# PSUM banks and waits for turning expert outputs back to rows in the closing trip of the MoE item loop

A Trainium2 kernel in raw Bass, reviewed for correctness before it was run.

## The reference

~~~python
import math
import jax, jax.numpy as jnp
from jax import lax
import numpy as np
D_MODEL = 1024
BATCH = 1
SEQ = 1024
DEPTH = 1
MEM_LEN = 256
CONV_CH = D_MODEL // 4
CONV_K = 3
DIFF_HEADS = 4
DIFF_QK_DIM = D_MODEL // 16
DIFF_V_DIM = 2 * DIFF_QK_DIM
MEM_HEADS = 4
MEM_HEAD_DIM = D_MODEL // 16
DIFF_QK_TOTAL = DIFF_HEADS * 2 * DIFF_QK_DIM
DIFF_V_TOTAL = DIFF_HEADS * DIFF_V_DIM
MEM_TOTAL = MEM_HEADS * MEM_HEAD_DIM
IN_WIDTH = 3 * CONV_CH + 2 * DIFF_QK_TOTAL + DIFF_V_TOTAL + MEM_TOTAL
MIX_WIDTH = CONV_CH + DIFF_V_TOTAL + MEM_TOTAL
IN_SPLITS = (CONV_CH, 2 * CONV_CH, 3 * CONV_CH,
             3 * CONV_CH + DIFF_QK_TOTAL,
             3 * CONV_CH + 2 * DIFF_QK_TOTAL,
             3 * CONV_CH + 2 * DIFF_QK_TOTAL + DIFF_V_TOTAL)
N_BUCKETS = 32
MAX_DISTANCE = 128
Q_BLOCK = 128
N_EXPERTS = 32
TOP_K = 4
D_EXPERT = D_MODEL
SWIGLU_ALPHA = 1.702
SWIGLU_LIMIT = 7.0
EXPERT_BLOCK = 128
EPS = 1e-5
NEG = -1e30
kernel_name = "hymba_conv_diffattn_mem_moe_block"
def rmsnorm(x, g):
    xf = x.astype(jnp.float32)
    y = xf * lax.rsqrt(jnp.mean(xf * xf, axis=-1, keepdims=True) + EPS)
    return (y * g.astype(jnp.float32)).astype(x.dtype)
def causal_short_conv(u, w):
    rhs = w[:, None, :].astype(u.dtype)
    return lax.conv_general_dilated(
        u, rhs, window_strides=(1,), padding=[(CONV_K - 1, 0)],
        dimension_numbers=("NWC", "WIO", "NWC"), feature_group_count=u.shape[-1])
def t5_bucket(n):
    max_exact = N_BUCKETS // 2
    nf = jnp.maximum(n, 1).astype(jnp.float32)
    large = max_exact + (jnp.log(nf / max_exact) / math.log(MAX_DISTANCE / max_exact)
                         * (N_BUCKETS - max_exact)).astype(jnp.int32)
    large = jnp.minimum(large, N_BUCKETS - 1)
    return jnp.where(n < max_exact, n, large)
def diff_attention(q, k, v, lam, rel_bias):
    S = q.shape[1]
    scale = DIFF_QK_DIM ** -0.5
    outs = []
    for i in range(S // Q_BLOCK):
        q0 = i * Q_BLOCK
        kv_len = q0 + Q_BLOCK
        qb = q[:, q0:kv_len]
        kb = k[:, :kv_len]
        vb = v[:, :kv_len]
        s = jnp.einsum("bqhcd,bkhcd->bhcqk", qb, kb).astype(jnp.float32) * scale
        q_pos = q0 + jnp.arange(Q_BLOCK, dtype=jnp.int32)
        k_pos = jnp.arange(kv_len, dtype=jnp.int32)
        dist = q_pos[:, None] - k_pos[None, :]
        bias = jnp.transpose(rel_bias[t5_bucket(jnp.maximum(dist, 0))], (2, 0, 1)).astype(jnp.float32)
        s = jnp.where((dist >= 0)[None, None, None], s + bias[None, :, None], NEG)
        p = jax.nn.softmax(s, axis=-1)
        p_diff = p[:, :, 0] - lam * p[:, :, 1]
        outs.append(jnp.einsum("bhqk,bkhd->bqhd", p_diff.astype(vb.dtype), vb))
    return jnp.concatenate(outs, axis=1)
def memory_attention(qm, mem_h, w_mem_kv):
    B, M, _ = mem_h.shape
    kv = mem_h @ w_mem_kv
    km, vm = jnp.split(kv, 2, axis=-1)
    km = km.reshape(B, M, MEM_HEADS, MEM_HEAD_DIM)
    vm = vm.reshape(B, M, MEM_HEADS, MEM_HEAD_DIM)
    s = jnp.einsum("bshd,bmhd->bhsm", qm, km).astype(jnp.float32) * (MEM_HEAD_DIM ** -0.5)
    p = jax.nn.softmax(s, axis=-1)
    return jnp.einsum("bhsm,bmhd->bshd", p.astype(vm.dtype), vm)
def moe_ffn(h, router_w, router_b, w_gate_up, b_gate_up, w_down, b_down):
    T, D = h.shape
    logits = (h @ router_w).astype(jnp.float32) + router_b.astype(jnp.float32)
    top_logit, top_idx = lax.top_k(logits, TOP_K)
    gates = jax.nn.softmax(top_logit, axis=-1)
    n_slots = T * TOP_K
    flat_e = top_idx.reshape(-1).astype(jnp.int32)
    flat_tok = jnp.repeat(jnp.arange(T, dtype=jnp.int32), TOP_K)
    flat_g = gates.reshape(-1)
    order = jnp.argsort(flat_e)
    sorted_e = flat_e[order]
    counts = jnp.bincount(flat_e, length=N_EXPERTS).astype(jnp.int32)
    padded = (counts + EXPERT_BLOCK - 1) // EXPERT_BLOCK * EXPERT_BLOCK
    start = jnp.cumsum(counts) - counts
    pad_end = jnp.cumsum(padded)
    pad_start = pad_end - padded
    dest = pad_start[sorted_e] + jnp.arange(n_slots, dtype=jnp.int32) - start[sorted_e]
    n_blocks = -(-n_slots // EXPERT_BLOCK) + N_EXPERTS
    n_pad = n_blocks * EXPERT_BLOCK
    tok_buf = jnp.full((n_pad,), T, jnp.int32).at[dest].set(flat_tok[order])
    gate_buf = jnp.zeros((n_pad,), jnp.float32).at[dest].set(flat_g[order])
    block_e = jnp.searchsorted(pad_end, jnp.arange(n_blocks, dtype=jnp.int32) * EXPERT_BLOCK, side="right")
    block_e = jnp.minimum(block_e, N_EXPERTS - 1).astype(jnp.int32)
    h_pad = jnp.concatenate([h, jnp.zeros((1, D), h.dtype)], axis=0)
    def expert_block(args):
        tok, g, e = args
        xb = h_pad[tok]
        gu = xb @ w_gate_up[e] + b_gate_up[e]
        gate, up = jnp.split(gu, 2, axis=-1)
        gate = jnp.minimum(gate, SWIGLU_LIMIT)
        up = jnp.clip(up, -SWIGLU_LIMIT, SWIGLU_LIMIT)
        act = (up + 1.0) * (gate * jax.nn.sigmoid(SWIGLU_ALPHA * gate))
        y = act @ w_down[e] + b_down[e]
        return y * g[:, None].astype(y.dtype)
    yb = lax.map(expert_block, (tok_buf.reshape(n_blocks, EXPERT_BLOCK),
                                gate_buf.reshape(n_blocks, EXPERT_BLOCK), block_e))
    out = jax.ops.segment_sum(yb.reshape(n_pad, D), tok_buf, num_segments=T + 1)
    return out[:T]
def setup_inputs(seed: int = 0) -> dict:
    key = jax.random.key(seed)
    ks = jax.random.split(key, 20)
    f32 = jnp.float32
    L, D = DEPTH, D_MODEL
    nrm = lambda k, shape, s: jax.random.normal(k, shape, f32) * s
    gain = lambda k, shape: 1.0 + 0.01 * jax.random.normal(k, shape, f32)
    return {
        "x": jax.random.normal(ks[0], (BATCH, SEQ, D), f32),
        "mem": jax.random.normal(ks[1], (BATCH, MEM_LEN, D), f32),
        "rel_bias": nrm(ks[2], (N_BUCKETS, DIFF_HEADS), 0.5),
        "attn_norm_g": gain(ks[3], (L, D)),
        "w_mix_in": nrm(ks[4], (L, D, IN_WIDTH), D ** -0.5),
        "conv_w": nrm(ks[5], (L, CONV_K, CONV_CH), CONV_K ** -0.5),
        "lambda_qk": nrm(ks[6], (L, 4, DIFF_QK_DIM), 0.1),
        "diff_subln_g": gain(ks[7], (L, DIFF_V_DIM)),
        "mem_norm_g": gain(ks[8], (L, D)),
        "w_mem_kv": nrm(ks[9], (L, D, 2 * MEM_TOTAL), D ** -0.5),
        "w_mix_out": nrm(ks[10], (L, MIX_WIDTH, D), MIX_WIDTH ** -0.5),
        "ffn_norm_g": gain(ks[11], (L, D)),
        "router_w": nrm(ks[12], (L, D, N_EXPERTS), D ** -0.5),
        "router_b": nrm(ks[13], (L, N_EXPERTS), 0.01),
        "w_gate_up": nrm(ks[14], (L, N_EXPERTS, D, 2 * D_EXPERT), D ** -0.5),
        "b_gate_up": nrm(ks[15], (L, N_EXPERTS, 2 * D_EXPERT), 0.01),
        "w_down": nrm(ks[16], (L, N_EXPERTS, D_EXPERT, D), D_EXPERT ** -0.5),
        "b_down": nrm(ks[17], (L, N_EXPERTS, D), 0.01),
        "final_norm_g": gain(ks[18], (D,)),
    }
def reference(x, mem, rel_bias, attn_norm_g, w_mix_in, conv_w, lambda_qk, diff_subln_g,
              mem_norm_g, w_mem_kv, w_mix_out, ffn_norm_g, router_w, router_b,
              w_gate_up, b_gate_up, w_down, b_down, final_norm_g):
    B, S, D = x.shape
    for l in range(DEPTH):
        lam_init = 0.8 - 0.6 * math.exp(-0.3 * l)
        h = rmsnorm(x, attn_norm_g[l])
        proj = h @ w_mix_in[l]
        u, g_b, g_c, q, k, v, qm = jnp.split(proj, IN_SPLITS, axis=-1)
        y_conv = g_b * causal_short_conv(g_c * u, conv_w[l])
        lq = lambda_qk[l].astype(jnp.float32)
        lam = jnp.exp(jnp.sum(lq[0] * lq[1])) - jnp.exp(jnp.sum(lq[2] * lq[3])) + lam_init
        q = q.reshape(B, S, DIFF_HEADS, 2, DIFF_QK_DIM)
        k = k.reshape(B, S, DIFF_HEADS, 2, DIFF_QK_DIM)
        v = v.reshape(B, S, DIFF_HEADS, DIFF_V_DIM)
        o = diff_attention(q, k, v, lam, rel_bias)
        o = rmsnorm(o, diff_subln_g[l]) * (1.0 - lam_init)
        y_diff = o.reshape(B, S, DIFF_V_TOTAL).astype(x.dtype)
        mem_h = rmsnorm(mem, mem_norm_g[l])
        y_mem = memory_attention(qm.reshape(B, S, MEM_HEADS, MEM_HEAD_DIM), mem_h, w_mem_kv[l])
        y_mem = y_mem.reshape(B, S, MEM_TOTAL)
        mix = jnp.concatenate([y_conv, y_diff, y_mem], axis=-1)
        x = x + mix @ w_mix_out[l]
        h = rmsnorm(x, ffn_norm_g[l]).reshape(B * S, D)
        x = x + moe_ffn(h, router_w[l], router_b[l], w_gate_up[l], b_gate_up[l],
                        w_down[l], b_down[l]).reshape(B, S, D)
    return rmsnorm(x, final_norm_g)
_drawn_inputs = setup_inputs
def setup_inputs(seed=0):
    import zlib
    import numpy as np
    out = dict(_drawn_inputs(seed))
    spreads = {}
    factors = {'diff_subln_g': 19.639,
     'mem_norm_g': 23.475,
     'b_gate_up': 34.859,
     'b_down': 118.953,
     'final_norm_g': 193.134,
     'ffn_norm_g': 5.739,
     'router_b': 19.197}
    for name, (base, spread) in spreads.items():
        noise = np.random.default_rng([zlib.crc32(name.encode()), seed]).standard_normal(out[name].shape)
        drawn = base * np.exp(spread * noise) if base else spread * noise
        out[name] = __import__('jax').numpy.asarray(drawn.astype(out[name].dtype))
    for name, factor in factors.items():
        out[name] = (out[name] * factor).astype(out[name].dtype)
    return out
~~~

## The kernel before

This version passed the check below.

Parts that the change does not touch are left out, as marked.

~~~python
import math
from contextlib import ExitStack
import numpy as np
import concourse.bass as bass
from concourse import mybir
f32 = mybir.dt.float32
f32r = mybir.dt.float32r
bf16 = mybir.dt.bfloat16
i32 = mybir.dt.int32
u32 = mybir.dt.uint32
ALU = mybir.AluOpType
ACT = mybir.ActivationFunctionType
AX = mybir.AxisListType
P = 128
D = 1024
S = 1024
KD = D // P
NT = S // P
HALF = 512
MEM = 256
HEADS = 4
QK = 64
VD = 128
UW = 256
EXPERTS = 32
TOPK = 4
BUCKETS = 32
MAX_DISTANCE = 128
EPS = 1e-5
NEG = -1e30
LAM_INIT = 0.8 - 0.6 * math.exp(-0.3 * 0)
ALPHA = 1.702
LIMIT = 7.0
SCALE = QK ** -0.5
SLOTS = 12
PHASE1_SLOTS = 4
GU_UNITS = 8
CAP = 384
BLOCKS = CAP // P
MAX_ITEMS = EXPERTS + S * TOPK // CAP
SIZES = [128, 144, 160, 176, 192, 224, 256, 288, 320, 352, 384]
LIST = EXPERTS * S
LIST_PAD = P
ROWS = S + P
LINE = S + P
# ... lines 46 to 53 left out
def hymba_kernel(nc, a, out):
    ctx = ExitStack()
    with ctx:
        def sb(name, shape, dt=f32):
            return ctx.enter_context(nc.sbuf_tensor(name, shape, dt))
        def sem(name):
            return ctx.enter_context(nc.semaphore(name))
        line_d = nc.dram_tensor("bias_line", (HEADS, LINE), f32, kind="Internal").ap()
        h_d = nc.dram_tensor("normed_rows", (ROWS, D), f32, kind="Internal").ap()
        acc_d = nc.dram_tensor("residual_rows", (ROWS, D), f32, kind="Internal").ap()
        list_d = nc.dram_tensor("expert_lists", (LIST + LIST_PAD, 2), f32, kind="Internal").ap()
        with ExitStack() as early_ctx:
            def early_sb(name, shape):
                return early_ctx.enter_context(nc.sbuf_tensor(name, shape, f32r))
# ... lines 68 to 196 left out
        ps = ctx.enter_context(nc.psum_tensor("ps", [P, 8, 512], f32))
# ... lines 198 to 232 left out
        for u in range(10):
# ... lines 234 to 239 left out
            if u in (7, 8):
                groups += [(u, "v", t, 0) for t in range(0, NT, 2)]
            else:
                groups += [(u, "t", m, half) for half in range(2) for m in range(2)]
        groups += [(10, "km", 0, 0), (11, "vm", 0, 0)]
        groups += [(-1, "rev", n // 2, n % 2) for n in range(2 * HEADS)]
        wide = {0: conv_u, 1: conv_b, 2: conv_c, 9: qmT}
        def group_dest(g):
            u, kind, x, half = groups[g]
            if kind == "v":
                return v_rows[:, x:x + 2, UW * (u - 7):UW * (u - 7) + UW]
            if kind == "line":
                return line[:, 512 * x:512 * x + 512]
            if kind == "rev":
                return master[:, x, HALF * half:HALF * half + HALF]
            if kind == "mem":
                return memT[:, x:x + 2, :]
            if kind == "bgu":
                return bguT[:, :, :].rearrange("p e m -> p (e m)")
            if kind == "bdn":
                return bdnT[:, :, :].rearrange("p e m -> p (e m)")
            if kind == "km":
                return kmT
            if kind == "vm":
                return vm
            if u in wide:
                return wide[u][:, x, HALF * half:HALF * half + HALF]
            to, first = (qT, 3) if u < 5 else (kT, 5)
            return to[:, 2 * (u - first) + x, HALF * half:HALF * half + HALF]
        def group_source(g):
            bank = ps[:, g % 8, :]
            kind = groups[g][1]
            if kind in ("v", "km", "vm", "mem"):
                return bank.rearrange("p (a n) -> p a n", a=2)
            return {"line": bank[0:HEADS, :], "bdn": bank[:, 0:256]}.get(kind, bank)
        NG = len(groups)
        first_of = {kind: min(g for g in range(NG) if groups[g][1] == kind) for kind in ("line", "bgu", "rev")}
        last_of = [max(g for g in range(NG) if groups[g][0] == u) for u in range(12)]
        conv_ready = max(g for g in range(NG) if groups[g][0] in (0, 1, 2))
        def for_size(eng, kind, body, low=0, high=len(SIZES) + 1):
            if high - low == 1:
                body(SIZES[low] if low < len(SIZES) else 0)
                return
            mid = (low + high) // 2
            with eng.If(kind < mid + 1):
                for_size(eng, kind, body, low, mid)
            with eng.Else():
                for_size(eng, kind, body, mid, high)
        DOT_LINKS = 14
        CONV_LINKS = DOT_LINKS + 11
        block = ctx.enter_context(nc.Block())
        @block.sync
        def _(sp):
            x_v = a["x"][0]
            mem_v = a["mem"][0]
            def load_x(t):
                src = x_v[P * t:P * t + P, :] if t < NT else mem_v[P * (t - NT):P * (t - NT) + P, :]
                sp.dma_start(x_tile(t), src).then_inc(s_x[t], 16)
            def load_unit(n):
                if n >= PHASE1_SLOTS:
                    sp.wait_ge(s["proj_done"], last_of[n - PHASE1_SLOTS] + 1)
                sp.dma_start(slot(n % PHASE1_SLOTS), units[n]).then_inc(s_w[n % PHASE1_SLOTS], 16)
            load_x(0)
            for n, name in enumerate(("attn_norm_g", "mem_norm_g")):
# ... lines 304 to 374 left out
            with sp.Fori(0, MAX_ITEMS) as k:
                here = sp.value_load(table[2:3, bass.ds(k + 2, 1)], min_val=0, max_val=CAP + 1)
                with sp.If(here > 0):
                    e = sp.value_load(table[0:1, bass.ds(k + 2, 1)], min_val=0, max_val=EXPERTS - 1)
                    for u in range(SLOTS):
                        if u < GU_UNITS:
                            sp.wait_ge(s["gate_ready"] if u % 2 == 0 else s["up_ready"], k * 8 + (2 * (u // 2) + 2))
                        else:
                            sp.wait_ge(s["down_ready"], k * 8 + (2 * (u - GU_UNITS) + 2))
# ... lines 384 to 400 left out
        def _(pool):
            pool.memset(ident[:, :], 0.0).then_inc(s["pool_chain"], 1)
            pool.wait_ge(s["pool_chain"], 1)
            pool.affine_select(out=ident[:, :], in_=ident[:, :], compare_op=ALU.not_equal, fill=1.0, base=0,
# ... lines 405 to 431 left out
            for i in range(NT):
# ... lines 433 to 435 left out
                for c in range(TOPK):
                    pool.indirect_dma_start(
                        list_d[:, :], bass.IndirectOffsetOnAxis(ap=dest_i[:, i, c:c + 1], axis=0),
                        pay[:, i, c, :], None).then_inc(s["listed"], 16)
            pool.wait_ge(s["listed"], 16 * NT * TOPK)
            pool.wait_ge(s["xn_out0"], 16 * NT // 2)
# ... lines 442 to 446 left out
            def gather(entry):
                size = pool.value_load(table[2:3, entry], min_val=0, max_val=CAP + 1)
                for b in range(BLOCKS):
# ... lines 450 to 453 left out
                    with pool.Else():
                        pool.dma_start(nothing[0:1, 2 * b, :], ident[0:1, 0:16]).then_inc(s_gather[b], 16)
            for b in range(BLOCKS):
                pool.dma_start(nothing[0:1, 2 * b + 1, :], ident[0:1, 0:16]).then_inc(s_scatter[b], 16)
            load_list(slice(0, CAP))
            pool.wait_ge(s["idx_in"], 16)
# ... lines 460 to 465 left out
            with pool.Fori(0, MAX_ITEMS + 1) as it:
# ... lines 467 to 478 left out
                with pool.If(size_last > 0):
                    for b in range(BLOCKS):
                        with pool.If(size_last > P * b + 1):
                            pool.wait_ge(s_yact[b], it + 1)
                            pool.wait_ge(s_ydve[b], it + 1)
                            if b > 0:
                                pool.wait_ge(s_scatter[b - 1], it * 16 + 16)
                            pool.sem_inc(s["pool_waited"], 1)
                            pool.indirect_dma_start(
                                acc_d[:, :], bass.IndirectOffsetOnAxis(ap=idx_last.bitcast(i32)[:, b, 0:1], axis=0),
                                y_rows[:, b, :], None, compute_op=ALU.add).then_inc(s_scatter[b], 16)
                        with pool.Else():
                            pool.dma_start(nothing[0:1, 2 * b + 1, :], ident[0:1, 0:16]).then_inc(s_scatter[b], 16)
                    for b in range(BLOCKS):
                        pool.wait_ge(s_scatter[b], it * 16 + 16)
# ... lines 494 to 496 left out
                with pool.If(size_now > 0):
                    pool.tensor_copy(idx_last[:, :, :], idx_now[:, :, :]).then_inc(s["pool_chain"], 1)
                    pool.wait_ge(s["pool_chain"], it + 15)
                    pool.sem_inc(s["pool_waited"], 1)
                    pool.tensor_copy(idx_now[:, :, :], idx_next[:, :, :]).then_inc(s["idx_moved"], 1)
        @block.tensor
        def _(pe):
# ... lines 504 to 506 left out
            pe.wait_ge(s["vecs_in"], 48)
            pe.transpose(ps[:, 0, 0:22], vecs[:, :], ident[0:22, 0:22]).then_inc(s["vecT_ps"], 1)
            for t in range(NT):
                pe.wait_ge(s["x_normed"], t + 1)
# ... lines 511 to 518 left out
            for g in range(NG):
# ... lines 520 to 533 left out
                if g >= 8:
                    pe.wait_ge(s["proj_act"] if g % 2 == 0 else s["proj_dve"], g // 2 - 3)
                w = slot(u % PHASE1_SLOTS)
                bank = ps[:, g % 8, :]
# ... lines 538 to 609 left out
            NU = NT * HEADS
# ... lines 611 to 654 left out
            for i in range(NT + 2):
                if i < NT:
# ... lines 657 to 659 left out
                    mhi, mlo = mix_parts(i)
                    for half in range(2):
                        for q in (2 * half, 2 * half + 1):
                            whi = w_out_hi(q).rearrange("p (k c) -> p k c", k=KD)
                            wlo = w_lo(12 + q).rearrange("p (k c) -> p k c", k=KD)
                            to = ps[:, 2 * (i % 2) + half, UW * (q % 2):UW * (q % 2) + UW]
                            for k in range(KD):
                                mm(to, mhi[:, k, :], whi[:, k, :], k == 0, False)
# ... lines 668 to 670 left out
                if 1 <= i <= NT:
# ... lines 672 to 678 left out
                    for k in range(KD):
                        last = pe.transpose(ps[:, 5 + k // 4, P * (k % 4):P * (k % 4) + P], wk[:, 2 + j % 2, P * k:P * k + P], ident[:, :])
                    last.then_inc(s["e_hT"], 1)
                if i + 2 < NT:
# ... lines 683 to 692 left out
                if i >= 2:
                    j = i - 2
                    pe.wait_ge(s["e_chosen"], j + 1)
                    if j >= 1:
                        pe.wait_ge(s["e_rank_read"], j)
                    for b in range(j + 1):
                        last = mm(ps[:, 5, 0:EXPERTS], (tri if b == j else ones_b)[:, :], chosen_b[:, b, :], b == 0, b == j)
                    last.then_inc(s["e_rank"], 1)
            pe.wait_ge(s["e_rank_read"], NT)
            for b in range(NT):
                last = mm(ps[:, 5, 0:EXPERTS], ones_b[:, :], chosen_b[:, b, :], b == 0, b == NT - 1)
            last.then_inc(s["e_rank"], 1)
            pe.wait_ge(s["tab_f"], 1)
            pe.transpose(ps[0:4, 4, 0:64], table_f[:, :], ident[0:64, 0:64]).then_inc(s["tab_ps"], 1)
            pe.wait_ge(s["tab_made"], 1)
            def turn_x(b, done):
                pe.wait_ge(s_gather[b], done * 16 + 16)
                if b > 0:
                    pe.wait_ge(s_xact[b - 1], done + 1)
                    pe.wait_ge(s_xdve[b - 1], done + 1)
                for half in range(2):
                    for k in range(4):
                        last = pe.transpose(ps[:, 4 + half, P * k:P * k + P],
                                            xg[:, b, HALF * half + P * k:HALF * half + P * k + P], ident[:, :])
                    last.then_inc(s_xps[b], 1)
            def turn_y(b, it):
                if b > 0:
                    pe.wait_ge(s_yact[b - 1], it + 1)
                    pe.wait_ge(s_ydve[b - 1], it + 1)
                for half in range(2):
                    for m in range(4):
                        last = pe.transpose(ps[:, 6 + half, P * m:P * m + P], yT[:, 4 * half + m, P * b:P * b + P], ident[:, :])
                    last.then_inc(s_yps[b], 1)
            def turn_rows(it, size_last, size_next):
                for b in range(BLOCKS):
                    if size_next is not None:
                        with pe.If(size_next > P * b + 1):
                            turn_x(b, it + 1)
                        with pe.Else():
                            pe.sem_inc(s_xps[b], 2)
                    with pe.If(size_last > P * b + 1):
                        turn_y(b, it)
                    with pe.Else():
                        pe.sem_inc(s_yps[b], 2)
            def up_products(it, n):
                for b in range(-(-n // P)):
                    pe.wait_ge(s_xact[b], it + 1)
                    pe.wait_ge(s_xdve[b], it + 1)
                sizes = []
                for j in range(KD):
                    if j in (2, 4):
                        sizes.append(pe.value_load(table[2:3, bass.ds(it + j - 2, 1)], min_val=0, max_val=CAP + 1))
                    for bank, side, read, ready in ((j % 2, 0, "gate_read", "gate_ready"), (2 + j % 2, 1, "up_read", "up_ready")):
                        u = 2 * (j // 2) + side
                        if j % 2 == 0:
                            pe.wait_ge(s_w[home(u)], arrived(u, it))
                        if j < 2:
                            pe.wait_ge(s["yT_act"] if j == 0 else s["yT_dve"], it * 4 + 1 + side)
                        else:
                            pe.wait_ge(s[read], it * 8 + 1 + (j - 1))
                        for k in range(KD):
                            last = mm(ps[:, bank, 0:n], slot(home(u))[:, k, P * (j % 2):P * (j % 2) + P], xT[:, k, 0:n], k == 0, k == KD - 1)
                        last.then_inc(s[ready], 1)
                return sizes
            def down_products(it, n):
                for m in range(KD):
# ... lines 759 to 761 left out
                    if m >= 4:
                        pe.wait_ge(s["yT_act"] if m % 2 == 0 else s["yT_dve"], it * 4 + 2 + (m - 4) // 2 + 1)
                    if m == 1:
                        pe.wait_ge(s["up_read"], it * 8 + 9)
                    for k in range(KD):
                        if m == 0 and k in (0, 6, 7):
                            pe.wait_ge(s["act_ready"], it * 8 + 1 + (6 if k == 0 else k + 1))
                        last = mm(ps[:, m % 4, 0:n], slot(home(u))[:, k, P * (m % 2):P * (m % 2) + P], actT[:, k, 0:n], k == 0, k == KD - 1)
                    last.then_inc(s["down_ready"], 1)
            for b in range(BLOCKS):
                turn_x(b, 0)
            with pe.Fori(0, MAX_ITEMS + 1) as it:
                kind_now = pe.value_load(table[3:4, bass.ds(it + 1, 1)], min_val=0, max_val=len(SIZES) + 1)
                def item(n):
                    if n > 0:
                        size_last, size_next = up_products(it, n)
                        turn_rows(it, size_last, size_next)
                        down_products(it, n)
                    else:
                        size_last = pe.value_load(table[2:3, bass.ds(it, 1)], min_val=0, max_val=CAP + 1)
                        pe.wait_ge(s["yT_act"], it * 4 + 2)
                        pe.wait_ge(s["yT_dve"], it * 4 + 2)
                        turn_rows(it, size_last, None)
                with pe.If(kind_now > 0):
                    for_size(pe, kind_now, item)
        @block.scalar
        def _(act):
# ... lines 789 to 795 left out
            for t in range(10):
                act.wait_ge(s_x[t], 16)
                act.activation(r_mem[:, 2 * S:2 * S + D], x_tile(t), ACT.Square, accum_out=ssq[:, t:t + 1]).then_inc(s["act_chain"], 1)
                act.wait_ge(s["act_chain"], t + 1)
                act.activation(std[:, t:t + 1], ssq[:, t:t + 1], ACT.Sqrt, scale=1.0 / D, bias=eps[:, :]).then_inc(s["x_std"], 1)
                if t == 7:
                    high_part(0)
                if t in (3, 7):
# ... lines 804 to 806 left out
                    for k in range(KD):
                        act.activation(hT_hi[:, k, HALF * (t // 4):HALF * (t // 4) + HALF], ps[:, k, :], ACT.Identity, scale=attn_g[:, k:k + 1]).then_inc(s["h_act"], 1)
                if t == 7:
                    high_part(1)
            for g in range(0, NG, 2):
# ... lines 812 to 824 left out
                act.activation(group_dest(g), group_source(g), ACT.Copy,
                               scale=1.0 / SCALE if groups[g][1] == "line" else 1.0).then_inc(s["proj_act"], 1)
            act.wait_ge(s["dve_chain"], DOT_LINKS)
            act.activation(lam[:, 2:4], lam[:, 0:2], ACT.Exp).then_inc(s["lam_exp"], 1)
            for i in range(NT + 1):
# ... lines 830 to 839 left out
                if i >= 1:
                    j = i - 1
                    act.wait_ge(s["ms_turned"], j + 1)
                    if j >= 2:
                        act.wait_ge(s["ms_av"], j - 1)
                    act.activation(wk[:, 2 + j % 2, 0:512], ps[:, 4, :], ACT.Copy).then_inc(s["ms_t_act"], 1)
            NU = NT * HEADS
            act.wait_ge(s["ms_turned"], NT)
# ... lines 848 to 854 left out
            for j in range(NU + 2):
                if j < NU:
                    exponentials(j, 0)
                if j >= 2:
                    n = j - 2
                    i, h = divmod(n, HEADS)
                    act.wait_ge(s["ds_av"], n + 1)
                    act.activation(o_all[:, i, VD * h:VD * h + VD], ps[:, 6 + n % 2, 0:VD], ACT.Copy,
                                   scale=d_inv[:, n % 3, 0:1]).then_inc(s["ds_out"], 1)
                    act.wait_ge(s["ds_out"], n + 1)
                    act.activation(sq_junk[:, :], o_all[:, i, VD * h:VD * h + VD], ACT.Square,
                                   accum_out=o_ssq[:, n:n + 1]).then_inc(s["ds_sq"], 1)
                if 1 <= j <= NU:
# ... lines 868 to 870 left out
                    if n >= 2:
                        act.wait_ge(s["ds_av"], n - 1)
                    act.activation(wk[:, 4 + n % 2, 0:P * nb], ps[:, 4:6, :].rearrange("p b n -> p (b n)")[:, 0:P * nb], ACT.Copy)\
                        .then_inc(s["ds_t_act"], 1)
                if j < NU:
                    exponentials(j, 1)
                if NU - 16 <= j < NU:
                    q, part = divmod(j - (NU - 16), 4)
                    cols = slice(HALF * part, HALF * part + HALF)
                    act.wait_ge(s_w[q], 16 * 4)
                    act.activation(w_out_hi(q)[:, cols], ring[:, q, cols], ACT.Copy).then_inc(s["wo_high"], 1)
            act.wait_ge(s["ds_sq"], NU)
            act.activation(o_std[:, :], o_ssq[:, :], ACT.Sqrt, scale=1.0 / VD, bias=eps[:, :]).then_inc(s["ds_sq"], 1)
            def mix_high(i):
                if i >= 2:
                    act.wait_ge(s["e_mix"], 2 * (i - 1))
                high, _ = mix_parts(i)
                act.activation(high[:, 0:2, :], conv_b[:, :, P * i:P * i + P], ACT.Copy)
                act.activation(high[:, 6:8, :], mixT[:, 6:8, P * i:P * i + P], ACT.Copy)
                act.wait_ge(s["e_oT"], i + 1)
                act.activation(high[:, 2:6, :], ps[:, 4, :].rearrange("p (h t) -> p h t", h=HEADS), ACT.Copy).then_inc(s["e_high"], 1)
            for i in range(3):
                mix_high(i)
            for i in range(1, NT + 1):
                j = i - 1
                act.wait_ge(s["e_x2"], 2 * j + 2)
                act.activation(wk[:, 4, :], wk[:, j % 2, :], ACT.Square, accum_out=e_ssq[:, j:j + 1]).then_inc(s["act_chain"], 1)
                act.wait_ge(s["act_chain"], 10 + j + 1)
                act.activation(e_std[:, j:j + 1], e_ssq[:, j:j + 1], ACT.Sqrt, scale=1.0 / D, bias=eps[:, :]).then_inc(s["e_x2_sq"], 1)
                act.wait_ge(s["e_hT"], j + 1)
                if j >= 1:
                    act.wait_ge(s["e_log"], j)
                act.activation(h2T[:, 0:4, :], ps[:, 5, :].rearrange("p (k t) -> p k t", t=P), ACT.Copy).then_inc(s["e_hT_act"], 1)
                if i + 2 < NT:
                    mix_high(i + 2)
                act.wait_ge(s["e_chosen"], j + 1)
                act.activation(top_exp[:, :], top8[:, 0:TOPK], ACT.Exp, bias=top_neg[:, :], accum_out=top_sum[:, :]).then_inc(s["e_exp"], 1)
            act.preload_act_table(ACT.Sigmoid)
            act.wait_ge(s["tab_made"], 1)
            def read_x(b, done):
                act.wait_ge(s_xps[b], done * 2 + 1)
                act.activation(xT[:, 0:4, P * b:P * b + P], ps[:, 4, :].rearrange("p (k t) -> p k t", t=P), ACT.Copy)\
                    .then_inc(s_xact[b], 1)
            def read_y(b, it):
                act.wait_ge(s_yps[b], it * 2 + 1)
                act.wait_ge(s["idx_moved"], it + 1)
                act.wait_ge(s_scatter[b], it * 16)
                act.activation(y_rows[:, b, 0:512], ps[:, 6, :], ACT.Copy, scale=idx_last[:, b, 1:2]).then_inc(s_yact[b], 1)
            def read_rows(it, size_last, size_next):
                for b in range(BLOCKS):
                    if size_next is not None:
                        with act.If(size_next > P * b + 1):
                            read_x(b, it + 1)
                        with act.Else():
                            act.sem_inc(s_xact[b], 1)
                    with act.If(size_last > P * b + 1):
                        read_y(b, it)
                    with act.Else():
                        act.sem_inc(s_yact[b], 1)
            def gate_sigmoids(it, n):
                for j in range(KD):
                    act.wait_ge(s["gate_read"], it * 8 + 1 + (j + 1))
                    act.wait_ge(s["act_ready"], it * 8 + 1 + max(j - 1, 0))
                    act.activation(sig_b[:, j % 2, 0:n], gate_b[:, j % 2, 0:n], ACT.Sigmoid, scale=ALPHA).then_inc(s["sig_ready"], 1)
            def down_part(it, n):
                act.wait_ge(s["bias_now"], it * 2 + 2)
                for m in range(0, KD, 2):
                    act.wait_ge(s["down_ready"], it * 8 + (m + 1))
                    act.activation(yT[:, m, 0:n], ps[:, m % 4, 0:n], ACT.Identity, bias=b_now[:, 16 + m:17 + m]).then_inc(s["yT_act"], 1)
            for b in range(BLOCKS):
                read_x(b, 0)
            act.sem_inc(s["sig_ready"], 1)
            act.sem_inc(s["yT_act"], 2)
            with act.Fori(0, MAX_ITEMS + 1) as it:
                kind_now = act.value_load(table[3:4, bass.ds(it + 1, 1)], min_val=0, max_val=len(SIZES) + 1)
                with act.If(kind_now > 0):
                    size_last = act.value_load(table[2:3, bass.ds(it, 1)], min_val=0, max_val=CAP + 1)
                    size_next = act.value_load(table[2:3, bass.ds(it + 2, 1)], min_val=0, max_val=CAP + 1)
                    def item(n):
                        if n > 0:
                            gate_sigmoids(it, n)
                            read_rows(it, size_last, size_next)
                            down_part(it, n)
                        else:
                            read_rows(it, size_last, None)
                    for_size(act, kind_now, item)
            for t in range(NT):
                act.wait_ge(s_final[t % 4], 16 * (t // 4 + 1))
                act.activation(wk[:, 4, :], wk[:, t % 4, :], ACT.Square, accum_out=e_ssq[:, t:t + 1]).then_inc(s["act_chain"], 1)
                act.wait_ge(s["act_chain"], 18 + t + 1)
                act.activation(e_std[:, t:t + 1], e_ssq[:, t:t + 1], ACT.Sqrt, scale=1.0 / D, bias=eps[:, :]).then_inc(s_fsq, 1)
        @block.vector
        def _(dve):
# ... lines 964 to 975 left out
            for t in range(10):
                dve.wait_ge(s["x_std"], t + 1)
                link(dve.reciprocal(rstd[:, t:t + 1], std[:, t:t + 1]))
                dve.tensor_scalar(x_tile(t), x_tile(t), rstd[:, t:t + 1], None, ALU.mult).then_inc(s["x_normed"], 1)
                if t == 7:
                    low_part(0)
# ... lines 982 to 998 left out
            for g in range(1, NG, 2):
# ... lines 1000 to 1008 left out
                elif groups[g][1] == "line":
                    dve.tensor_scalar(group_dest(g), group_source(g), 1.0 / SCALE, None, ALU.mult).then_inc(s["proj_dve"], 1)
                else:
                    dve.tensor_copy(group_dest(g), group_source(g)).then_inc(s["proj_dve"], 1)
# ... lines 1013 to 1027 left out
            for i in range(NT + 2):
                if i < NT:
# ... lines 1030 to 1032 left out
                    if i >= 2:
                        dve.wait_ge(s["ms_exp"], 4 * (i - 1))
                    dve.tensor_scalar(m_neg[:, i % 2, :], m_max[:, i % 2, :], -SCALE, None, ALU.mult).then_inc(s["ms_max"], 1)
                    dve.wait_ge(s["ms_exp"], 4 * (i + 1))
                    link(dve.reciprocal(m_inv[:, i % 2, :], m_sum[:, i % 2, :]))
# ... lines 1038 to 1052 left out
            NU = NT * HEADS
# ... lines 1054 to 1111 left out
            for i in range(NT + 2):
                if i < NT:
# ... lines 1114 to 1116 left out
                    for half in range(2):
                        dve.wait_ge(s["e_mix"], 2 * i + half + 1)
                        x_half = wk[:, i % 2, HALF * half:HALF * half + HALF]
                        dve.tensor_tensor(x_half, ps[:, 2 * (i % 2) + half, :], x_half, ALU.add).then_inc(s["e_x2"], 1)
                    dve.wait_ge(s["e_x2_sq"], i + 1)
                    link(dve.reciprocal(e_rstd[:, i:i + 1], e_std[:, i:i + 1]))
# ... lines 1123 to 1147 left out
                    for c in range(1, TOPK):
                        to = chosen_b[:, j, :] if c == TOPK - 1 else chosen[:, :]
                        ins = dve.scalar_tensor_tensor(out=to, in0=iota_e[:, :], scalar=top_e[:, j, c:c + 1], in1=chosen[:, :],
                                                       op0=ALU.is_equal, op1=ALU.add)
                        if c < TOPK - 1:
                            link(ins)
                        else:
                            ins.then_inc(s["e_chosen"], 1)
                    dve.wait_ge(s["e_exp"], j + 1)
                    link(dve.reciprocal(top_inv[:, :], top_sum[:, :]))
                    link(dve.tensor_scalar(pay[:, j, :, 1], top_exp[:, :], top_inv[:, :], None, ALU.mult))
                if 1 <= i <= NT:
                    j = i - 1
# ... lines 1161 to 1177 left out
            link(dve.tensor_tensor(start, end, nch, ALU.subtract))
            link(dve.tensor_scalar(tmp, end, jj, None, ALU.is_le))
            link(dve.reduce_sum(t1[:, 0:1], tmp, axis=AX.X))
            link(dve.scalar_tensor_tensor(out=tmp, in0=start, scalar=jj, in1=start, op0=ALU.is_le, op1=ALU.mult))
            link(dve.tensor_reduce(t1[:, 1:2], tmp, axis=AX.X, op=ALU.max))
            link(dve.scalar_tensor_tensor(out=oh, in0=iota_e[0:64, :], scalar=t1[:, 0:1], in1=cnt, op0=ALU.is_equal, op1=ALU.mult))
            link(dve.reduce_sum(t1[:, 2:3], oh, axis=AX.X))
            link(dve.tensor_tensor(t1[:, 3:4], jj, t1[:, 1:2], ALU.subtract))
            link(dve.scalar_tensor_tensor(out=t1[:, 4:5], in0=t1[:, 3:4], scalar=-float(CAP), in1=t1[:, 2:3], op0=ALU.mult, op1=ALU.add))
            link(dve.tensor_scalar(t1[:, 4:5], t1[:, 4:5], float(CAP), None, ALU.min))
            link(dve.tensor_scalar(t1[:, 5:6], t1[:, 0:1], float(EXPERTS), None, ALU.is_lt))
            link(dve.scalar_tensor_tensor(out=t1[:, 5:6], in0=jj, scalar=0.0, in1=t1[:, 5:6], op0=ALU.is_ge, op1=ALU.mult))
            link(dve.tensor_tensor(table_f[:, 0:1], t1[:, 0:1], t1[:, 5:6], ALU.mult))
            link(dve.tensor_scalar(t1[:, 6:7], t1[:, 3:4], float(CAP), None, ALU.mult))
            link(dve.scalar_tensor_tensor(out=t1[:, 6:7], in0=t1[:, 0:1], scalar=float(S), in1=t1[:, 6:7], op0=ALU.mult, op1=ALU.add))
            link(dve.tensor_tensor(table_f[:, 1:2], t1[:, 6:7], t1[:, 5:6], ALU.mult))
            link(dve.scalar_tensor_tensor(out=table_f[:, 2:3], in0=t1[:, 4:5], scalar=1.0, in1=t1[:, 5:6], op0=ALU.add, op1=ALU.mult))
            link(dve.tensor_scalar(t1[:, 7:8], t1[:, 4:5], float(SIZES[0]), 1.0, ALU.is_gt, ALU.add))
            for n in SIZES[1:-1]:
                link(dve.scalar_tensor_tensor(out=t1[:, 7:8], in0=t1[:, 4:5], scalar=float(n), in1=t1[:, 7:8], op0=ALU.is_gt, op1=ALU.add))
            link(dve.tensor_tensor(t1[:, 8:9], t1[:, 7:8], t1[:, 5:6], ALU.mult))
            link(dve.tensor_scalar(t1[:, 9:10], end[:, EXPERTS - 1:EXPERTS], jj, float(len(SIZES) + 1), ALU.is_equal, ALU.mult))
            dve.tensor_tensor(table_f[:, 3:4], t1[:, 8:9], t1[:, 9:10], ALU.add).then_inc(s["tab_f"], 1)
            dve.wait_ge(s["tab_ps"], 1)
            dve.tensor_copy(table[:, :], ps[0:4, 4, 0:64]).then_inc(s["tab_made"], 1)
            dve.wait_ge(s["tab_made"], 1)
            def read_x(b, done):
                dve.wait_ge(s_xps[b], done * 2 + 2)
                dve.tensor_copy(xT[:, 4:8, P * b:P * b + P], ps[:, 5, :].rearrange("p (k t) -> p k t", t=P)).then_inc(s_xdve[b], 1)
            def read_y(b, it):
                dve.wait_ge(s_yps[b], it * 2 + 2)
                dve.wait_ge(s["idx_moved"], it + 1)
                dve.wait_ge(s_scatter[b], it * 16)
                dve.tensor_scalar(y_rows[:, b, 512:1024], ps[:, 7, :], idx_last[:, b, 1:2], None, ALU.mult).then_inc(s_ydve[b], 1)
            def read_rows(it, size_last, size_next):
                for b in range(BLOCKS):
                    if size_next is not None:
                        with dve.If(size_next > P * b + 1):
                            read_x(b, it + 1)
                        with dve.Else():
                            dve.sem_inc(s_xdve[b], 1)
                    with dve.If(size_last > P * b + 1):
                        read_y(b, it)
                    with dve.Else():
                        dve.sem_inc(s_ydve[b], 1)
            def activations(it, n):
                dve.wait_ge(s["bias_now"], it * 2 + 2)
                for j in range(KD + 1):
                    if j < KD:
                        g, u = gate_b[:, j % 2, 0:n], up_b[:, j % 2, 0:n]
                        dve.wait_ge(s["gate_ready"], it * 8 + (j + 1))
                        dve.wait_ge(s["sig_ready"], it * 8 + 1 + max(j - 1, 0))
                        dve.wait_ge(s["act_ready"], it * 8 + 1 + max(j - 1, 0))
                        dve.tensor_scalar(g, ps[:, j % 2, 0:n], b_now[:, j:j + 1], LIMIT, ALU.add, ALU.min).then_inc(s["gate_read"], 1)
                        dve.wait_ge(s["up_ready"], it * 8 + (j + 1))
                        dve.tensor_scalar(u, ps[:, 2 + j % 2, 0:n], b_now[:, 8 + j:9 + j], LIMIT + 1.0, ALU.add, ALU.min).then_inc(s["up_read"], 1)
                    if j >= 1:
                        m = j - 1
                        g, u, sg = gate_b[:, m % 2, 0:n], up_b[:, m % 2, 0:n], sig_b[:, m % 2, 0:n]
                        dve.wait_ge(s["sig_ready"], it * 8 + 1 + j)
                        dve.wait_ge(s["up_read"], it * 8 + 1 + j)
                        dve.tensor_tensor(sg, g, sg, ALU.mult).then_inc(s["silu"], 1)
                        dve.wait_ge(s["silu"], it * 8 + j)
                        dve.scalar_tensor_tensor(out=actT[:, m, 0:n], in0=u, scalar=1.0 - LIMIT, in1=sg, op0=ALU.max, op1=ALU.mult)\
                            .then_inc(s["act_ready"], 1)
            def down_part(it, n):
                for m in range(1, KD, 2):
                    dve.wait_ge(s["down_ready"], it * 8 + (m + 1))
                    dve.tensor_scalar(yT[:, m, 0:n], ps[:, m % 4, 0:n], b_now[:, 16 + m:17 + m], None, ALU.add).then_inc(s["yT_dve"], 1)
            for b in range(BLOCKS):
                read_x(b, 0)
# ... lines 1249 to 1251 left out
            with dve.Fori(0, MAX_ITEMS + 1) as it:
                kind_now = dve.value_load(table[3:4, bass.ds(it + 1, 1)], min_val=0, max_val=len(SIZES) + 1)
                with dve.If(kind_now > 0):
                    e = dve.value_load(table[0:1, bass.ds(it + 1, 1)], min_val=0, max_val=EXPERTS - 1)
                    size_last = dve.value_load(table[2:3, bass.ds(it, 1)], min_val=0, max_val=CAP + 1)
                    size_next = dve.value_load(table[2:3, bass.ds(it + 2, 1)], min_val=0, max_val=CAP + 1)
                    dve.wait_ge(s["yT_act"], it * 4 + 2)
                    dve.wait_ge(s["yT_dve"], it * 4 + 2)
                    dve.tensor_copy(b_now[:, 0:16], bguT[:, bass.ds(e, 1), :].rearrange("p e m -> p (e m)")).then_inc(s["bias_now"], 1)
                    dve.tensor_copy(b_now[:, 16:24], bdnT[:, bass.ds(e, 1), :].rearrange("p e m -> p (e m)")).then_inc(s["bias_now"], 1)
                    def item(n):
                        if n > 0:
                            activations(it, n)
                            read_rows(it, size_last, size_next)
                            down_part(it, n)
                        else:
                            read_rows(it, size_last, None)
                    for_size(dve, kind_now, item)
            dve.wait_ge(s_gf, 16)
# ... lines 1271 to 1275 left out
_INS = ["x", "mem", "rel_bias", "attn_norm_g", "w_mix_in", "conv_w", "lambda_qk", "diff_subln_g", "mem_norm_g",
        "w_mem_kv", "w_mix_out", "ffn_norm_g", "router_w", "router_b", "w_gate_up", "b_gate_up", "w_down", "b_down",
        "final_norm_g"]
def kernel(**inputs):
# ... lines 1280 to 1286 left out
    for key, value in arrays.items():
        aps[key[3:]] = nc.dram_tensor(key, value.shape, mybir.dt.from_np(value.dtype), kind="ExternalInput").ap()
    out = nc.dram_tensor("out_rows", (1, S, D), f32, kind="ExternalOutput").ap()
# ... lines 1290 to 1293 left out
~~~

## The change

In the closing trip of the expert loop there is no next item, so the banks that normally receive transposed inputs (4 and 5) are free. The change lets the last item's output blocks alternate between banks 6/7 and banks 4/5. The tensor engine can then turn block 1 while block 0 is still being read, and a block waits only for the block two places before it. All other trips keep banks 6/7 and the wait on the previous block.

~~~diff
--- before.py
+++ after.py
@@ -275,8 +275,10 @@
         NG = len(groups)
         first_of = {kind: min(g for g in range(NG) if groups[g][1] == kind) for kind in ("line", "bgu", "rev")}
         last_of = [max(g for g in range(NG) if groups[g][0] == u) for u in range(12)]
         conv_ready = max(g for g in range(NG) if groups[g][0] in (0, 1, 2))
+        def y_bank(b, alone):
+            return 4 if alone and b % 2 == 1 else 6
         def for_size(eng, kind, body, low=0, high=len(SIZES) + 1):
             if high - low == 1:
                 body(SIZES[low] if low < len(SIZES) else 0)
                 return
@@ -714,15 +716,16 @@
                     for k in range(4):
                         last = pe.transpose(ps[:, 4 + half, P * k:P * k + P],
                                             xg[:, b, HALF * half + P * k:HALF * half + P * k + P], ident[:, :])
                     last.then_inc(s_xps[b], 1)
-            def turn_y(b, it):
-                if b > 0:
-                    pe.wait_ge(s_yact[b - 1], it + 1)
-                    pe.wait_ge(s_ydve[b - 1], it + 1)
+            def turn_y(b, it, alone):
+                before = b - (2 if alone else 1)
+                if before >= 0:
+                    pe.wait_ge(s_yact[before], it + 1)
+                    pe.wait_ge(s_ydve[before], it + 1)
                 for half in range(2):
                     for m in range(4):
-                        last = pe.transpose(ps[:, 6 + half, P * m:P * m + P], yT[:, 4 * half + m, P * b:P * b + P], ident[:, :])
+                        last = pe.transpose(ps[:, y_bank(b, alone) + half, P * m:P * m + P], yT[:, 4 * half + m, P * b:P * b + P], ident[:, :])
                     last.then_inc(s_yps[b], 1)
             def turn_rows(it, size_last, size_next):
                 for b in range(BLOCKS):
                     if size_next is not None:
@@ -730,9 +733,9 @@
                             turn_x(b, it + 1)
                         with pe.Else():
                             pe.sem_inc(s_xps[b], 2)
                     with pe.If(size_last > P * b + 1):
-                        turn_y(b, it)
+                        turn_y(b, it, size_next is None)
                     with pe.Else():
                         pe.sem_inc(s_yps[b], 2)
             def up_products(it, n):
                 for b in range(-(-n // P)):
@@ -910,22 +913,22 @@
             def read_x(b, done):
                 act.wait_ge(s_xps[b], done * 2 + 1)
                 act.activation(xT[:, 0:4, P * b:P * b + P], ps[:, 4, :].rearrange("p (k t) -> p k t", t=P), ACT.Copy)\
                     .then_inc(s_xact[b], 1)
-            def read_y(b, it):
+            def read_y(b, it, alone):
                 act.wait_ge(s_yps[b], it * 2 + 1)
                 act.wait_ge(s["idx_moved"], it + 1)
                 act.wait_ge(s_scatter[b], it * 16)
-                act.activation(y_rows[:, b, 0:512], ps[:, 6, :], ACT.Copy, scale=idx_last[:, b, 1:2]).then_inc(s_yact[b], 1)
+                act.activation(y_rows[:, b, 0:512], ps[:, y_bank(b, alone), :], ACT.Copy, scale=idx_last[:, b, 1:2]).then_inc(s_yact[b], 1)
             def read_rows(it, size_last, size_next):
                 for b in range(BLOCKS):
                     if size_next is not None:
                         with act.If(size_next > P * b + 1):
                             read_x(b, it + 1)
                         with act.Else():
                             act.sem_inc(s_xact[b], 1)
                     with act.If(size_last > P * b + 1):
-                        read_y(b, it)
+                        read_y(b, it, size_next is None)
                     with act.Else():
                         act.sem_inc(s_yact[b], 1)
             def gate_sigmoids(it, n):
                 for j in range(KD):
@@ -1203,22 +1206,22 @@
             dve.wait_ge(s["tab_made"], 1)
             def read_x(b, done):
                 dve.wait_ge(s_xps[b], done * 2 + 2)
                 dve.tensor_copy(xT[:, 4:8, P * b:P * b + P], ps[:, 5, :].rearrange("p (k t) -> p k t", t=P)).then_inc(s_xdve[b], 1)
-            def read_y(b, it):
+            def read_y(b, it, alone):
                 dve.wait_ge(s_yps[b], it * 2 + 2)
                 dve.wait_ge(s["idx_moved"], it + 1)
                 dve.wait_ge(s_scatter[b], it * 16)
-                dve.tensor_scalar(y_rows[:, b, 512:1024], ps[:, 7, :], idx_last[:, b, 1:2], None, ALU.mult).then_inc(s_ydve[b], 1)
+                dve.tensor_scalar(y_rows[:, b, 512:1024], ps[:, y_bank(b, alone) + 1, :], idx_last[:, b, 1:2], None, ALU.mult).then_inc(s_ydve[b], 1)
             def read_rows(it, size_last, size_next):
                 for b in range(BLOCKS):
                     if size_next is not None:
                         with dve.If(size_next > P * b + 1):
                             read_x(b, it + 1)
                         with dve.Else():
                             dve.sem_inc(s_xdve[b], 1)
                     with dve.If(size_last > P * b + 1):
-                        read_y(b, it)
+                        read_y(b, it, size_next is None)
                     with dve.Else():
                         dve.sem_inc(s_ydve[b], 1)
             def activations(it, n):
                 dve.wait_ge(s["bias_now"], it * 2 + 2)
~~~

## The check

The check is the build for the chip, then a run in the instruction-level simulator with its race detector on. The run must end, and the outputs must be finite and agree with the reference within bounds. The ways it can end:

A. it passes
B. a data race: two accesses to the same memory (SBUF, PSUM or DRAM) that nothing orders, a PSUM bank conflict among them
C. a semaphore race: a wait that different increments can meet, or an increment or clear that is not ordered with a wait and can change what the wait sees
D. deadlock or hang: instructions wait on each other for ever, whether the build finds the cycle, the simulator stops, or the run times out
E. NaN or inf turns up in an output or on the way
F. wrong values: finite, but they differ from the reference by more than the check allows
G. a read of memory that was never written or still holds another tile's data, or an access out of bounds
H. the build refuses the kernel: no space, an operand or instruction that the hardware rules do not allow, or a check of the builder such as low-precision accumulation
I. the chip stops the program with an error

## The review, before the run

**When the new path runs.** `alone` is `size_next is None`. On tensor, scalar and vector alike, that occurs only in the `n == 0` branch of `item`. With T items, column T+1 of row 3 holds `len(SIZES) + 1` = 12. `for_size` narrows 12 to `low` = 11, which gives `body(0)`. All three engines read the same table entry in the same trip, so they agree on the branch. Later columns hold 0 and are skipped.

**Bank choice.** Block 0 uses 6/7, block 1 uses 4/5 and block 2 uses 6/7. PE writes `y_bank(b, alone) + half`, ACT reads `y_bank(b, alone)` and DVE reads `y_bank(b, alone) + 1`. The halves match. With `alone` false, bank 6 and `before = b - 1` reproduce the old code.

**Banks 4/5 before block 1 (the least trusted place).** Block 1 in trip T now writes them with no wait of its own.
- In trip T-1, `size_next` comes from column T+1 of row 2. There `t1[:, 5:6]` is 0, because all 32 ends are at or below T. The size is therefore 0 and every `turn_x` and `read_x` takes its Else. Gate, up and down products use banks 0 to 3, so banks 4/5 are idle for that whole trip.
- The last readers are the `read_x` calls of trip T-2, which raise `s_xact[b]` and `s_xdve[b]` to T.
- PE in trip T-1 runs `pe.wait_ge(s_xact[b], it + 1)` and the `s_xdve` twin, with value T, for `b in range(-(-n // P))`.
- That range covers every block really read. Size 129 gives n = 144 and two blocks, 256 gives 256 and two, 257 gives 288 and three. `read_x` runs when size > 128b, the same set for any size above 0.
- So each old read precedes PE's new write by semaphore.
- T = 1 would be the odd case, because the prologue turns all three blocks regardless of size. With 4096 assignments and CAP = 384, T is at least 11.

**Banks 6/7 within trip T.** Block 2 overwrites block 0's banks after `s_yact[0]` and `s_ydve[0]` reach T+1. If block 2 runs, size exceeds 256, so block 0 ran and both increments follow real reads. Block 0's write after the reads of trip T-1 is ordered as before.

**Concurrent accesses.** While PE fills 4/5, ACT may read 6 and DVE may read 7. While PE fills 6/7 for block 2, they may read 4 and 5. Half 0 signals before half 1 starts on the other bank, so no bank is shared.

**Counts.** `s_yps[b]` still gains 2 per trip by either branch, so trip T starts at 2T and the waits 2T+1 and 2T+2 hold. `s_yact` and `s_ydve` still gain 1 from their single producers. PE drops some waits but no increments, and it has no later work that relied on them.

**Deadlock.** PE block 2 waits for the ACT and DVE reads of block 0, which need only block 0's transposes, `idx_moved` and the earlier scatter. There is no cycle, and the wait graph is a subset of the old one.

**SBUF.** `yT` is complete at `it * 4 + 2` on both semaphores, which PE awaits before `turn_rows`, and no later trip rewrites it. `y_rows[:, b]` is still guarded by `s_scatter[b] >= it * 16`, and Pool still waits on `s_yact[b]` and `s_ydve[b]` before the scatter.

**PSUM state and legality.** Four fp32 transposes fill all 512 columns of each bank, as `turn_x` does in the same banks. Nothing accumulates, and the output fits one bank per instruction. The Trainium skill's PSUM page requires guarding two engines per bank and quadrant, which the above meets.

**Numerics.** The values, scales and scatter order are unchanged.

Chances: A 93%, B 3%, C 1%, D 1%, E 0.3%, F 1%, G 0.3%, H 0.3%, I 0.1%.

Forecast: A

## The result

The version passed the check.

## Which parts matter

Each of these was run through the same check:

- the change without its part at lines 718 to 734 (from `def turn_y(b, it):`) of the kernel before: gave wrong values ("output 0 (1, 1024, 1024): relative error 1.387e-01 (under 2e-2 is asked for); farthest at (0, 368, 430): 646.6512451171875 for 37.5123405456543")

## Why

**Writer and readers must pick the same bank.** In the closing trip, PE fills `ps[:, y_bank(b, alone) + half, ...]`. ACT reads `ps[:, y_bank(b, alone), :]` and DVE reads `ps[:, y_bank(b, alone) + 1, :]`. All three call sites pass `size_next is None`, and `None` is passed only in the `n == 0` branch of `item`. All three engines reach that branch from the same `table[3:4, bass.ds(it + 1, 1)]` entry.

The run with a part left out shows what this agreement is worth. Without the tensor-engine part, PE puts block 1 in banks 6/7 while the readers take it from 4/5. The readers still wait for `s_yps[1]`, which PE still raises, so every access is ordered. What they find in 4/5 is older data, by the code the transposed inputs that `turn_x` last left there.

The result was finite wrong values, 1.387e-01 relative error. The farthest element has column 430, inside ACT's half `y_rows[:, b, 0:512]`. The run also shows that block 1 of the closing trip was really executed, so the pass is not due to an untaken branch.

**Banks 4/5 before block 1.** With `before = b - 2`, block 1 has no wait of its own. Let T be the number of items, so the closing trip is `it = T`.
- In trip T-1, `size_next` is column T+1 of row 2, which is 0. No `turn_x` or `read_x` runs, and the products use only banks 0 to 3.
- The last reads of 4/5 are therefore the `read_x` calls of trip T-2. They bring `s_xact[b]` and `s_xdve[b]` to T.
- PE waits for exactly T in trip T-1, through `pe.wait_ge(s_xact[b], it + 1)` and its twin, for each block the item has.
- An Else increment in trip T-1 cannot satisfy that wait early. In `item`, ACT's `gate_sigmoids` and DVE's `activations` come before `read_rows`, and they need products that PE issues after the wait.

**Banks 6/7 for block 2.** Block 2 reuses block 0's banks. The waits on `s_yact[before]` and `s_ydve[before]` with `before` = 0 and value T+1 follow block 0's reads. A size that admits block 2 also admits block 0, so those increments come from real reads.

**The other trips.** With `alone` false, `y_bank` returns 6 and `before` is `b - 1`, which is the old code. This matters because trips with a next item interleave `turn_x` into 4/5.

**Slips that would have broken it (not run).**
- Keeping bank 6 for every block with `before = b - 2` would let PE overwrite banks 6/7 while block 0 is being read.
- Using the alternating banks in ordinary trips would place outputs where `turn_x` puts the next inputs, with no wait in `turn_x` on the output readers of the same trip.

**What the evidence does not settle.** Only the tensor-engine part was left out; neither reader's part was tried alone. Nothing shown says whether the last item had more than 256 rows, so the block 2 wait may not have been exercised. No timing is given, so the gain is unknown.

## On a chip

The Trainium skill's PSUM page says that two engines in one bank and quadrant at once raise a collision error, while accesses to different banks ran clean. By the code, the new overlap (PE filling one bank pair while ACT and DVE read the other) stays on different banks, but no chip run is shown.

## The review in hindsight

The forecast was right. The deciding step was the trip count for banks 4/5. It named them "the least trusted place", found that trip T-1 leaves them idle, and closed the gap with `pe.wait_ge(s_xact[b], it + 1)` at value T, matching the block range to the sizes really read.

The short paragraph on bank choice is the one that the run with a part left out bears on: there writer and readers disagreed on the bank, and the values went wrong although everything was ordered.

One sentence is loose: "the wait graph is a subset of the old one". Block 2 now waits on block 0, where it used to wait on block 1. That wait previously belonged to block 1 and now comes later, so the conclusion stands.

The review also did not say why an Else increment of `s_xact` could not meet PE's wait early. The order inside `item` settles that.

## What to carry to other kernels

When a buffer's bank becomes a function of the trip, check that the writer and every reader evaluate it with the same arguments. The run without the writer's part shows that a mismatch can be fully ordered and appear only as wrong values. When a wait is dropped because a bank is said to be free, find the bank's last reader and the earlier wait on the writing engine that already covers it, with the semaphore value counted out.
